# A change to a kernel

A Trainium2 kernel in raw Bass. Each change is traced through the code before it is run; then its result is given, and at the end why.

## The inputs

From the reference program:

~~~python
D_MODEL = 1024
BATCH = 1
SEQ = 256
DEPTH = 1
RET_HEADS = 4
RET_DK = 256
RET_DV = 512
RET_CHUNK = 128
RET_QK_W = RET_HEADS * RET_DK
RET_V_W = RET_HEADS * RET_DV
ATT_GROUPS = ((128, 1), (512, 4), (2048, 16))
N_ATT_GROUPS = len(ATT_GROUPS)
ATT_HEADS_PER_GROUP = 4
ATT_HEAD_DIM = 128
ATT_GROUP_W = ATT_HEADS_PER_GROUP * ATT_HEAD_DIM
N_ATT_HEADS = N_ATT_GROUPS * ATT_HEADS_PER_GROUP
REL_BUCKETS = 32
REL_MAX_DIST = 2048
D_FF = 4 * D_MODEL
N_BRANCHES = 2
RMS_EPS = 1e-6
GN_EPS = 1e-5
ROPE_BASE = 10000.0
IN_SIZES = ([RET_QK_W, RET_QK_W, RET_V_W, RET_V_W]
            + [ATT_GROUP_W] * (3 * N_ATT_GROUPS)
            + [D_MODEL] * N_BRANCHES)
IN_COLS = sum(IN_SIZES)
IN_OFFSETS = [sum(IN_SIZES[:i + 1]) for i in range(len(IN_SIZES) - 1)]
DEPTH_2 = 2
MLA_HEADS = 8
MLA_NOPE = 64
MLA_ROPE = 32
MLA_V = 64
MLA_Q_RANK = 256
MLA_KV_RANK = 128
Q_BLOCK = 128
POS_MAX_OFFSET = 4096
MLSTM_HEADS = 4
MLSTM_DH = 64
MLSTM_CHUNK = 64
M_INIT = -1e30
TOP_K = 2
def setup_inputs(seed=0):
    out = dict(first_inputs(seed))
    for name, value in second_inputs(seed + 1).items():
        if name != "x":
            out[name + "_2"] = value
    return out
def setup_inputs(seed=0):
    import zlib
    import numpy as np
    out = dict(_drawn_inputs(seed))
    spreads = {}
    factors = {'norm1_g': 3.435,
     'ret_gn_g': 5.767,
     'ret_gn_b': 5.675,
     'norm2_g': 2.747,
     'mla_q_norm_2': 8.0,
     'mla_kv_norm_2': 8.0,
     'mlstm_norm_2': 8.0,
     'ssd_conv_b_2': 8.0,
     'ssd_d_2': 8.0,
     'ssd_norm_2': 6.902,
     'router_group_b_2': 8.0,
     'router_expert_b_2': 7.161}
    for name, (base, spread) in spreads.items():
        noise = np.random.default_rng([zlib.crc32(name.encode()), seed]).standard_normal(out[name].shape)
        drawn = base * np.exp(spread * noise) if base else spread * noise
        out[name] = __import__('jax').numpy.asarray(drawn.astype(out[name].dtype))
    for name, factor in factors.items():
        out[name] = (out[name] * factor).astype(out[name].dtype)
    return out
~~~

## The kernel

This version passes the check below. Parts that the changes do not touch are left out, as marked.

~~~python
from contextlib import ExitStack
import concourse.bass as bass
import numpy as np
from concourse import mybir
F32 = mybir.dt.float32
F32R = mybir.dt.float32r
I32 = mybir.dt.int32
ALU = mybir.AluOpType
ACT = mybir.ActivationFunctionType
AX = mybir.AxisListType
P = 128
S = 256
TOK = S // P
D = 1024
KC = D // P
NT = 512
RH, RDK, RDV = 4, 256, 512
GROUPS = ((128, 1), (512, 4), (2048, 16))
AH, ADH = 4, 128
N_AH = len(GROUPS) * AH
BUCKETS, MAX_DIST = 32, 2048
# ... lines 22 to 33 left out
ROW_B, ROW_LO = 32, 64
NEG = -1e30
UNIT = 1024
SLOTS = 4
RAW = 8
PIECE = 2
UP = 4
# ... lines 41 to 43 left out
U_RET_IN = 0
# ... lines 45 to 49 left out
U_WO = U_ATT_OUT + 4
U_MLP = U_WO + 8
U_LAYERS = U_MLP + FF_TILES * 8
# ... lines 53 to 62 stand in the diff
def hidden_hi(e, q):
    return 4 * (e - 1) + 2 * q + 2
# ... lines 65 to 71 left out
PRE = 3
# ... lines 73 to 94 left out
T_H1 = 0
T_RET = T_H1 + 4
T_ATT = T_RET + 4 * RH
T_MERGE = T_ATT + 4
T_H2 = T_MERGE + 8
# ... lines 100 to 118 left out
HALVES = 2
# ... lines 120 to 139 left out
def head_at(p, after):
    q = p - after
# ... lines 142 to 148 stand in the diff
    return sum(k < n for k in DVE_LO)
def raw_slot(k):
    return k % (RAW - PIECE) if k < U_MIX else k % RAW
def raw_round(k):
    return k // (RAW - PIECE) + 1 if k < U_MIX else k // RAW + N_ADA - 1
def program(nc, A):
    ctx = ExitStack()
    with ctx:
# ... lines 157 to 160 left out
        def sem(name):
            return ctx.enter_context(nc.semaphore(name))
        w_raw = sb("w_raw", [P, RAW, UNIT])
        w_hi = sb("w_hi", [P, SLOTS, UNIT], F32R)
        w_lo = sb("w_lo", [P, SLOTS, UNIT], F32R)
        xT = sb("xT", [P, KC, 2, S], F32R)
        xT_hi, xT_lo = xT[:, :, 0, :], xT[:, :, 1, :]
# ... lines 168 to 170 left out
        x_sb = sb("x_sb", [P, TOK, D])
        mod = sb("mod", [P, 6 * D])
        ident = sb("ident", [P, P])
        with nc.sbuf_tensor("arena", [P, 20480], F32) as arena:
            pass
        arena_r = sb("arena_r", [P, 20480], F32R)
        scr = sb("scr", [P, 2, 384])
        sm = sb("sm", [P, 896])
        pos_i = sb("pos_i", [P, TOK], I32)
        og_i = sb("og_i", [P, EGROUPS + 1], I32)
        G = pb("G", [P, 2, NT])
# ... lines 182 to 195 stand in the diff
        lo_ready = sem("lo_ready")
        lo_dve = sem("lo_dve")
# ... lines 198 to 203 left out
        unit_used = sem("unit_used")
        t_ready = sem("t_ready")
        t_hi = sem("t_hi")
# ... lines 207 to 209 left out
        mod_sum = sem("mod_sum")
        mod_out = sem("mod_out")
# ... lines 212 to 214 left out
        bias_row = sem("bias_row")
        bias_rows_out = sem("bias_rows_out")
        sumsq_ready = sem("sumsq_ready")
        bias_stored = sem("bias_stored")
        h_ready = sem("h_ready")
# ... lines 220 to 273 left out
        t_lo = sem("t_lo")
        acc_ready = sem("acc_ready")
        ffn_h = sem("ffn_h")
        tab_split = sem("tab_split")
        onehot_round = sem("onehot_round")
        decay_loaded = sem("decay_loaded")
        scale_sum = sem("scale_sum")
        scale_out = sem("scale_out")
        ada_summed = sem("ada_summed")
        rope_done = sem("rope_done")
        rs_out = sem("rs_out")
        rs_ready = sem("rs_ready")
        acc_free = sem("acc_free")
# ... lines 287 to 333 left out
        qkT = arena[:, 12288:16384].rearrange("p (c s) -> p c s", s=S)
        W = arena[:, 16384:18432]
# ... lines 336 to 349 stand in the diff
        var = [sm[:, 16 + t:17 + t] for t in range(TOK)]
        ccol, csil = sm[:, 0:8], sm[:, 8:16]
# ... lines 352 to 453 left out
            return AC[:, 2 * tile_i + b, :].rearrange("p (c n) -> p c n", n=P)
        def spans(d):
# ... lines 456 to 463 stand in the diff
            def piece(at, s):
                src = A["w_stream"][at] if isinstance(at, int) else A["w_stream"][bass.ds(at, 1), :, :].rearrange("o p n -> p (o n)")
                sp.dma_start(w_raw[:, s * PIECE:(s + 1) * PIECE, :].rearrange("p u n -> p (u n)"), src).then_inc(raw_landed[s], 16)
            def lows_done(n):
                if n <= U_JOINED:
                    sp.wait_ge(lo_ready, n - of_dve(n))
                    if of_dve(n):
                        sp.wait_ge(lo_dve, of_dve(n))
                else:
# ... lines 473 to 504 stand in the diff
            sp.dma_start(inv_row, A["inv_freq"].partition_broadcast(P)).then_inc(pos_loaded, 16)
            sp.dma_start(pos_i[:, :], A["pos_col"]).then_inc(pos_loaded, 16)
            for r in range(1, U_MIX // (RAW - PIECE)):
                for s in range(2 if r == 1 else 0, n_ring):
                    if s == n_ring - 1:
                        sp.wait_ge(ada_used, ADA_FIRST + PIECE * r)
# ... lines 511 to 513 left out
                if r == 2:
                    sp.dma_start(arena[:, 18432:19968], A["const1"][:, 0:1536]).then_inc(decay_loaded, 16)
            for s in range(n_ring):
                if s == n_ring - 1:
                    sp.wait_ge(ada_used, ADA_FIRST + (N_ADA - 2) * KC)
                else:
                    sp.wait_ge(lo_ready, U_MIX - (RAW - PIECE) + PIECE * (s + 1))
# ... lines 521 to 525 left out
            def expert_piece(at, s):
                src = A["w_expert"][bass.ds(at, 1), :, :].rearrange("o p n -> p (o n)")
                sp.dma_start(w_raw[:, s * PIECE:(s + 1) * PIECE, :].rearrange("p u n -> p (u n)"), src).then_inc(raw_landed[s], 16)
            for l in range(LAYERS):
# ... lines 530 to 536 left out
                def first_units(at):
                    for u, done_sem in enumerate((unit_landed, raw_landed[0])):
                        src = A["w_expert"][bass.ds(at, 1), :, u * UNIT:(u + 1) * UNIT].rearrange("o p n -> p (o n)")
                        sp.dma_start(w_raw[:, u, :], src).then_inc(done_sem, 16)
# ... lines 541 to 556 left out
            for t in range(TOK):
                for b in range(HALVES):
                    cols = slice(b * NT, (b + 1) * NT)
                    sp.wait_ge(x_ready, HALVES * (LAYERS * TOK + t) + b + 1)
                    sp.dma_start(A["out"][0, t * P:(t + 1) * P, cols], x_sb[:, t, cols]).then_inc(out_stored, 16)
            sp.wait_ge(out_stored, 16 * TOK * HALVES)
        @block.gpsimd
        def _(pool):
            pool.memset(mod[:, 2 * D:], 0.0).then_inc(mod_cleared_b, 1)
            def lo(n, k, width):
                raw = raw_slot(n + k) if isinstance(n, int) else k % RAW
                pool.wait_ge(hi_ready, n + (k + 1))
                for a in range(0, UNIT, width):
                    cols = slice(a, a + width)
# ... lines 571 to 576 left out
            pool.wait_ge(bias_in_loaded, 32)
# ... lines 578 to 587 stand in the diff
                lo_round(i * RAW, UNIT // 2)
# ... lines 589 to 616 left out
        def _(act):
# ... lines 618 to 629 left out
            def his(a, b, n=0):
                for k in range(a, b):
                    hi(n, k)
# ... lines 633 to 652 left out
            def square(at, t, c):
                act.wait_ge(res_ready, at + HALVES * t + c + 1)
                act.activation(h_sb[:, t, c * NT:(c + 1) * NT], x_sb[:, t, c * NT:(c + 1) * NT], ACT.Square,
                               accum_out=ssq[:, HALVES * t + c:HALVES * t + c + 1]).then_inc(sumsq_ready, 1)
            def turn_hi_x(n, t, amid=None):
                for b in range(2):
                    if b == 1 and amid:
                        amid()
                    act.wait_ge(t_ready, n + b + 1)
                    act.activation(xT_hi[:, 4 * b:4 * b + 4, t * P:(t + 1) * P],
                                   T[:, b, :].rearrange("p (c n) -> p c n", n=P), ACT.Copy).then_inc(t_hi, 1)
            def activate(n_done):
                act.wait_ge(unit_used, n_done)
                act.activation(tile(0), G[:, :, :], ACT.Relu).then_inc(act_out, 1)
            def hidden_half(e, q):
                act.wait_ge(unit_used, done(U_MLP + UP + 8 * (e - 1) + 2 * (q + 1)))
                act.activation(hid_half[q], hid_banks(q)[:, :, S:], ACT.Copy).then_inc(hidden_act, 1)
            def hidden_round(e, q):
# ... lines 671 to 677 stand in the diff
            act.dma_start(tab[0:BUCKETS, :], A["rel_bias"]).then_inc(bias_in_loaded, 16)
            act.wait_ge(mod_cleared_b, 1)
# ... lines 680 to 712 stand in the diff
                def turned(q, tk):
                    act.wait_ge(rqk_ready, 2 * q + tk + 1)
# ... lines 715 to 727 stand in the diff
                    turned(q, tk)
                if 6 <= j < 6 + RH:
                    h = j - 6
                    act.wait_ge(ro_ready, h + 1)
                    act.activation(tile(h), AC[:, 2:4, :], ACT.Copy).then_inc(ro_out, 1)
                    his(U_RET_IN + UP * (j + 2), U_RET_IN + UP * (j + 2) + 1)
                    root(R_GN + h, sm[:, 32 + 2 * h:34 + 2 * h])
                if 8 <= j < N_RET_IN:
# ... lines 736 to 742 stand in the diff
                    return
                flat = A["rel_scratch"].rearrange("h p n -> h (p n)")[g * AH:(g + 1) * AH, :]
                for t, (c0, n) in enumerate(((0, P), (P, S))):
                    a = S - 1 - t * P
                    src = flat[:, a:a + P * (2 * S - 1)].rearrange("h (p n) -> p h n", n=2 * S - 1)[:, :, 0:n]
                    act.dma_start(rel[g][:, :, c0:c0 + n], src).then_inc(rel_loaded[g], 16)
            down_his(0, U_RET_OUT, T_RET, 2 * RH, load_bias)
            his(U_ATT_IN + SLOTS, POS0 - UP + SLOTS)
            for p in range(-UP, N_POS):
# ... lines 752 to 754 left out
                if k is not None:
# ... lines 756 to 758 left out
                    act.activation(a_e[:, k % 2, 0:P], scr[:, k % 2, 0:P], ACT.Exp, bias=anm[:, 2 * k:2 * k + 1],
                                   accum_out=aden[:, 2 * k:2 * k + 1])
                    act.activation(a_e[:, k % 2, P:384], scr[:, k % 2, P:384], ACT.Exp, bias=anm[:, 2 * k + 1:2 * k + 2],
                                   accum_out=aden[:, 2 * k + 1:2 * k + 2]).then_inc(ae_ready, 1)
# ... lines 763 to 1069 left out
        def _(pe):
            def mm3(out, xh, xl, wh, wl, start, stop):
                pe.matmul(out, xh, wh, start=start, stop=False)
                pe.matmul(out, xh, wl, start=False, stop=False)
                return pe.matmul(out, xl, wh, start=False, stop=stop)
            def low_half(n, k):
                if not isinstance(n, int) or n + k >= U_JOINED:
                    pe.wait_ge(lo_ready, n + (k + 1))
                elif k in DVE_LO:
                    pe.wait_ge(lo_dve, of_dve(k + 1))
                else:
                    pe.wait_ge(lo_ready, k + 1 - of_dve(k))
# ... lines 1082 to 1130 left out
            def up_normed(n, k, banks, tn, src, ready, at, turned=None, busy=(0, 0), late=0, width=NT):
                def half(t, u):
                    if u % (UP // HALVES) == 0:
                        pe.wait_ge(t_lo, tn + 2 * t + u // (UP // HALVES) + 1)
                turn_x(tn, 0, src, ready, at, busy)
                if turned:
                    turned()
                for u in range(UP):
                    if u == UP - 1:
                        turn_x(tn + 2, 1, src, ready, at + HALVES)
                        keep_busy(AC[:, 0, :], late)
                    half(0, u)
                    up_tile(n, k, u, 0, banks, None, width)
                for u in range(UP):
                    half(1, u)
                    up_tile(n, k, u, 1, banks, None, width)
# ... lines 1147 to 1193 left out
            def down_pairs(n, k, t, src, pairs, before=None, tail=True, tail4=None):
                for q in range(pairs + 1):
# ... lines 1196 to 1205 left out
                    if q >= 1:
                        pe.wait_ge(t_lo, t + 2 * q)
# ... lines 1208 to 1211 left out
            def hidden_up(e):
                for u in range(UP):
# ... lines 1214 to 1217 left out
                    elif u == 2:
                        pe.wait_ge(t_lo, T_MLP + TOK)
                    pe.wait_ge(lo_ready, k + 1)
                    bank, s = hid_banks(q)[:, b, :], k % SLOTS
                    for c in range(KC):
                        w = slice(c * P, (c + 1) * P)
                        pe.matmul(bank.rearrange("p (x n) -> p x n", x=2), w_hi[:, s, w], xT[:, c, :, :], start=c == 0, stop=False)
# ... lines 1225 to 1261 stand in the diff
                    pe.wait_ge(rope_done, j + 1)
                    if n >= 2:
# ... lines 1264 to 1276 left out
            def ret_out(h):
                b, v = h % 2, tile(4 + h)
                pe.wait_ge(rs_out, h + 1)
                if h >= 1:
                    pe.wait_ge(ro_out, h)
# ... lines 1282 to 1313 stand in the diff
                        pe.wait_ge(g_free, G_CREDIT + (j - 1 if j != 4 else 2))
                    else:
                        pe.wait_ge(rg_gated, j - 9)
                    up(0, U_RET_IN + j * UP, (G, AC)[j % 2])
# ... lines 1318 to 1377 left out
            pe.wait_ge(ao_out, N_AH)
# ... lines 1379 to 1385 left out
                pe.wait_ge(merged_ready, q // 2 + 1)
            down_pairs(0, U_ATT_OUT, T_ATT, lambda q: tile(0)[:, :, q * 256:(q + 1) * 256], 2, att_head)
# ... lines 1388 to 1394 stand in the diff
            hidden_up(1)
            down(0, U_MLP + 2 * UP, 4, True, False)
            for e in range(1, FF_TILES):
                k, y_hi, y_lo = U_MLP + 8 + 8 * e, hid_hi[e % 2], hid_lo[e % 2]
# ... lines 1399 to 1801 left out
        def _(dve):
# ... lines 1803 to 1812 left out
            def lo_x_half(n, t, b):
                dve.wait_ge(t_hi, n + b + 1)
                chunks, s = slice(4 * b, 4 * b + 4), slice(t * P, (t + 1) * P)
# ... lines 1816 to 1831 left out
            def half(c):
                return slice(c * NT, (c + 1) * NT)
# ... lines 1834 to 1840 left out
            def rms_var(at, t):
# ... lines 1842 to 1844 left out
                dve.tensor_scalar(var[t], var[t], 1.0 / D, 1e-6, ALU.mult, ALU.add).then_inc(var_ready, 1)
# ... lines 1846 to 1851 left out
            def read_tile(dst, banks, n_done):
                dve.wait_ge(unit_used, n_done)
# ... lines 1854 to 1858 left out
            def scaled(t, c, A1, dst):
                dve.scalar_tensor_tensor(dst, x_sb[:, t, half(c)], var[t], A1[:, half(c)], ALU.mult, ALU.mult)
            def shifted(t, c, sh, src):
                dve.tensor_tensor(h_sb[:, t, half(c)], src, mod[:, sh * D + c * NT:sh * D + (c + 1) * NT], ALU.add).then_inc(h_ready, 1)
            def dve_lo(i):
# ... lines 1864 to 1879 stand in the diff
                for s in range(s0, s1):
                    q = (i * KC + s) // PIECE - 2 * (RAW // PIECE)
                    raw = RAW - PIECE + s % PIECE
                    dve.wait_ge(raw_landed[raw // PIECE], 16 * (q + 2))
                    dve.scalar_tensor_tensor(m, w_raw[:, raw, :], csil[:, s:s + 1], m, ALU.mult, ALU.add).then_inc(ada_used, 1)
                    dep()
                if s1 == KC:
                    dve.memset(sm[:, 892:893], 0.0).then_inc(ada_summed, 1)
            dve.memset(mod[:, 0:2 * D], 0.0).then_inc(mod_cleared_a, 1)
            dve.memset(sm[:, 892:893], 0.0).then_inc(unit_used, SLOTS)
# ... lines 1890 to 1899 left out
            dve.tensor_copy(tab_hi, tab)
            dep()
# ... lines 1902 to 1932 stand in the diff
                dve.wait_ge(unit_used, done(ret_tile_end(j)))
# ... lines 1934 to 1954 left out
            def group_norm(h):
                o, cols = tile(h), slice(h * RDV, (h + 1) * RDV)
# ... lines 1957 to 1991 left out
            dve.wait_ge(decay_loaded, 16)
# ... lines 1993 to 1999 stand in the diff
            ret_in_tile(7)
# ... lines 2001 to 2014 left out
            dve.wait_ge(unit_used, done(U_JOINED))
            dve.memset(sm[:, 893:894], 0.0).then_inc(lo_ready, len(DVE_LO))
# ... lines 2017 to 2085 left out
            def acc_wait(n, n_done, t, c):
                if (t, c) != (TOK - 1, HALVES - 1):
                    dve.wait_ge(acc_ready, n + HALVES * t + c + 1)
                else:
                    dve.wait_ge(unit_used, n_done)
# ... lines 2091 to 2102 left out
            def gated_residual(g, t, c):
                tmp = AC_tok[:, t, half(c)]
# ... lines 2105 to 2111 stand in the diff
                gated_residual(g, t, c)
            def scaled_and_shifted(t):
                for c in range(HALVES):
                    scaled(t, c, norm2_row, AC_tok[:, t, half(c)])
# ... lines 2116 to 2668 left out
def weight_stream(a):
# ... lines 2670 to 2680 left out
    for l in range(LAYERS):
# ... lines 2682 to 2696 left out
        we = a["router_expert_w_2"][l].transpose(1, 0, 2).reshape(D, EXPERTS)
        router = np.concatenate([a["router_group_w_2"][l], we], axis=1)
        affine = np.concatenate([a[k][l].reshape(KC, P).T for k in ("ln1_g_2", "ln1_b_2")], axis=1)
        router = np.concatenate([router.reshape(KC, P, -1).transpose(1, 0, 2).reshape(P, -1), affine], axis=1)
# ... lines 2701 to 2708 stand in the diff
    units = np.concatenate([ada[:first], mixed.reshape(-1, PIECE, P, UNIT), units[n_first:]], axis=0)
    return by_piece(units)
def by_piece(units):
    return np.ascontiguousarray(units.reshape(-1, PIECE, P, UNIT).transpose(0, 2, 1, 3)).reshape(-1, P, PIECE * UNIT)
# ... lines 2713 to 2715 left out
        both = np.concatenate([a["expert_w_gate_2"][l], a["expert_w_up_2"][l]], axis=2)
        for w, down in zip(both, a["expert_w_down_2"][l]):
            parts += [up_units(w), down_units(down)]
    return by_piece(np.concatenate(parts, axis=0))
def bucket_of(dist):
    exact = BUCKETS // 2
    d = np.maximum(dist, 1).astype(np.float32)
    scale = np.float32(np.log(MAX_DIST / exact))
    large = exact + (np.log(d / np.float32(exact)) / scale * np.float32(BUCKETS - exact)).astype(np.int32)
    return np.where(dist < exact, dist, np.minimum(large, BUCKETS - 1))
def shape_constants():
# ... lines 2727 to 2732 left out
    half = RDK // 2
# ... lines 2734 to 2759 left out
def kernel(**inputs):
# ... lines 2761 to 2763 left out
    arrays = shape_constants()
    arrays["w_stream"] = weight_stream(a)
    arrays["w_expert"] = expert_pieces(a)
    arrays["slot_iota"] = np.arange(1, S + 1, dtype=np.float32)
# ... lines 2768 to 2776 stand in the diff
                            ("ln1_g_2", "ln1_b_2", "ln2_g_2", "ln2_b_2", "mla_q_norm_2", "mla_kv_norm_2", "mlstm_gate_bias_2",
                             "ssd_dt_bias_2", "ssd_a_log_2", "ssd_d_2", "ssd_norm_2", "mlstm_norm_2", "router_group_b_2",
                             "router_expert_b_2")]) for l in range(LAYERS)]
    arrays["rows2"] = np.stack(rows + rows[-1:])
# ... lines 2781 to 2783 left out
    arrays = {n: np.ascontiguousarray(v) for n, v in arrays.items()}
    nc = bacc.Bacc("TRN2", target_bir_lowering=False, num_devices=1)
    A = {n: nc.dram_tensor(n, v.shape, mybir.dt.from_np(v.dtype), kind="ExternalInput").ap() for n, v in arrays.items()}
    A["rel_scratch"] = nc.dram_tensor("rel_scratch", (N_AH, P + 1, NT), F32, kind="Internal").ap()
    A["out"] = nc.dram_tensor("out", a["x"].shape, F32, kind="ExternalOutput").ap()
# ... lines 2789 to 2791 left out
~~~

## The check

Each version is built for the chip and then run in the instruction-level simulator with its race detector on. The run must end, and the outputs must be finite and agree with the reference within bounds. A version can fail by a data race, a semaphore race, a deadlock, NaN or inf, wrong values, a read of memory that it has not written, or a refusal by the build. The simulator fills memory that was never written with NaN and refuses most reads of bytes that still belong to an earlier tile.

## Change 1, to the kernel above

~~~diff
--- before.py
+++ after.py
@@ -53,10 +53,12 @@
 ADA_ORDER = (1, 0, 2, 3, 4, 5)
 N_ADA = len(ADA_ORDER)
 U_MIX = 16 * 6
-ADA_DVE = (range(0, KC), range(3, KC))
-ADA_PE = range(0, 3)
-ADA_FIRST = sum(len(r) for r in ADA_DVE)
-DVE_LO = [U_RET_IN, U_RET_IN + 2 * SLOTS] + [U_RET_IN + UP * j - 1 for j in (11, 12, 13)]
+QUARTERS = 4
+QC = KC // QUARTERS
+QW = 2 * QC * P
+ADA_FIRST = QUARTERS * KC
+N_SUMMED = QUARTERS - 2
+DVE_LO = [U_RET_IN, U_RET_IN + 10] + [U_RET_IN + UP * j - 1 for j in (11, 12, 13)]
 U_JOINED = U_ATT_FIRST + UP
 def half_out(e, q):
     return 4 * (e - 1) + 2 * q + 1
@@ -142,7 +144,7 @@
     g, h = q // PER_GROUP, q % PER_GROUP // 2
     return g * AH + h if q >= 0 and q % 2 == 0 and g < len(GROUPS) and h < AH else None
 def first_unit(j, u):
-    return U_RET_IN + 2 * PRE * (u // 2) + 2 * j + u % 2
+    return U_RET_IN + PRE * u + j
 def ret_tile_end(j):
     return first_unit(j, UP - 1) + 1 if j < PRE else U_RET_IN + (j + 1) * UP
 def of_dve(n):
@@ -182,14 +184,14 @@
         AC = pb("AC", [P, 4, NT])
         T = pb("T", [P, 2, NT])
         AC_tok = AC[:, :, :].rearrange("p (t c) n -> p t (c n)", t=TOK)
-        half_landed = [sem("half_landed%d" % q) for q in range(KC // PIECE)]
+        quarter_landed = [sem("quarter_landed%d" % q) for q in range(2 * 2)]
         raw_landed = [sem("raw_landed%d" % s) for s in range(RAW // PIECE)]
         c_loaded = sem("c_loaded")
         mod_cleared_a = sem("mod_cleared_a")
         ada_b_loaded = sem("ada_b_loaded")
         ada_used = sem("ada_used")
         x_loaded = sem("x_loaded")
-        norm1_loaded = sem("norm1_loaded")
+        rstd_done = sem("rstd_done")
         ident_loaded = sem("ident_loaded")
         cst_loaded = sem("cst_loaded")
         pos_loaded = sem("pos_loaded")
@@ -336,14 +338,18 @@
         decay = arena[:, 18432:19968].rearrange("p (h n) -> p h n", h=RH)
         cosR = arena[:, 19968:20224].rearrange("p (t n) -> p t n", t=TOK)
         sinR = arena[:, 20224:20480].rearrange("p (t n) -> p t n", t=TOK)
-        half_home = [arena[:, a:a + UNIT] for a in (0, 1024, 12288, 13312, 14336, 15360, 2048, 5120)]
-        mod1 = mod[:, 0:2 * D].rearrange("p (c v n) -> p c v n", c=HALVES, v=2)
+        quarter_home = [w_raw[:, a:a + PIECE, :].rearrange("p u n -> p (u n)") for a in (4, 6)]
+        quarter_home += [arena[:, a:a + PIECE * UNIT] for a in (12288, 14336, 7680, 9728, 1536, 3584)]
+        mod1 = mod[:, 0:QUARTERS * QW].rearrange("p (q n) -> p q n", q=QUARTERS)
+        xs = W.rearrange("p (t n) -> p t n", t=TOK)
+        h_full = arena[:, 11776:12288]
+        a_col, s_col, g_col = [sm[:, a:a + KC] for a in (336, 344, 352)]
         onehot = arena[0:BUCKETS + 1, 0:1536].rearrange("p (g n) -> p g n", g=len(GROUPS))
-        onehot_r = arena_r[0:BUCKETS + 1, 13312:14848].rearrange("p (g n) -> p g n", g=len(GROUPS))
-        tab_hi, tab_lo = [arena_r[0:BUCKETS + 1, a:a + N_AH] for a in (14848, 14848 + N_AH)]
+        onehot_r = arena_r[0:BUCKETS + 1, 18432:19968].rearrange("p (g n) -> p g n", g=len(GROUPS))
+        tab_hi, tab_lo = [arena_r[0:BUCKETS + 1, a:a + N_AH] for a in (5632, 5632 + N_AH)]
         tab = sm[0:BUCKETS + 1, 480:480 + N_AH]
-        row_banks = [T[:, 0, :], T[:, 1, :]] + [AC[:, b, :] for b in range(2)]
-        bias_vec = arena[:, 6144:12288].rearrange("p (h n) -> p h n", h=N_AH)
+        row_banks = [AC[0:AH, 1 + g, :] for g in range(len(GROUPS))]
+        bias_vec = arena[0:AH, 6144:7680].rearrange("p (g n) -> p g n", g=len(GROUPS))
         h_sb = arena[:, 3072:5120].rearrange("p (t n) -> p t n", t=TOK)
         ones_col = sm[:, 894:895]
         norm2_row = arena[:, 12288:13312]
@@ -456,8 +462,10 @@
             return ((0, 0, S), (1, P, S)) if d == 0 else ((0, 0, P), (1, 0, S))
         def done(n):
             return n + SLOTS
-        def turn_bank(c, t):
-            return (AC[:, 2 + t, :], T[:, t, :])[c]
+        def turn_bank(q):
+            return T[:, q % 2, :]
+        def sum_cols(q):
+            return T[:, (q + 1) % 2, 0:2 * QC]
         turned_at = {2: (0,), 3: (1,), 4: (2, 3)}
         @block.sync
         def _(sp):
@@ -473,32 +481,31 @@
                     sp.wait_ge(lo_ready, n)
             n_ring = RAW // PIECE
             sp.dma_start(ccol, A["c_col"]).then_inc(c_loaded, 16)
-            for s in range(n_ring):
-                piece(s, s)
-                if s == 0:
-                    sp.wait_ge(mod_cleared_a, 1)
-                    sp.dma_start(mod[0:1, 0:2 * D], A["b_ada"][:, 0:2 * D]).then_inc(ada_b_loaded, 16)
-                if s == 1:
-                    sp.dma_start(x_sb[:, :, :], A["x"].rearrange("b (t p) d -> p (b t) d", p=P)).then_inc(x_loaded, 16)
-            sp.dma_start(W[:, 0:D], A["norm1_g"].partition_broadcast(P)).then_inc(norm1_loaded, 16)
+            sp.dma_start(x_sb[:, :, :], A["x"].rearrange("b (t p) d -> p (b t) d", p=P)).then_inc(x_loaded, 16)
+            piece(0, 2)
+            sp.wait_ge(mod_cleared_a, 1)
+            sp.dma_start(mod[0:1, 0:2 * D], A["b_ada"][:, 0:2 * D]).then_inc(ada_b_loaded, 16)
+            piece(1, 3)
+            sp.dma_start(g_col, A["norm1_g"]).then_inc(ident_loaded, 16)
             sp.dma_start(ident[:, :], A["identity"]).then_inc(ident_loaded, 16)
-            def first_weights(s):
-                sp.wait_ge(ada_used, PIECE * (s + 1))
-                piece(2 * n_ring + s, s)
-            def second_half(q):
-                for s in range(PIECE):
-                    sp.dma_start(half_home[PIECE * q + s], A["w_stream"][n_ring + q][:, s * UNIT:(s + 1) * UNIT]).then_inc(half_landed[q], 16)
-            sp.wait_ge(onehot_round, len(GROUPS))
-            second_half(0)
-            first_weights(0)
-            first_weights(1)
-            sp.wait_ge(bias_row, N_AH)
-            for q in range(1, KC // PIECE):
-                second_half(q)
-            first_weights(2)
-            for s in range(2):
-                lows_done(PIECE * (s + 1))
-                piece(3 * n_ring + s, s)
+            def first_units(s):
+                for u in range(PIECE):
+                    sp.dma_start(w_raw[:, s * PIECE + u, :], A["w_stream"][2 * n_ring + s][:, u * UNIT:(u + 1) * UNIT]).then_inc(raw_landed[s], 16)
+            def quarter(q):
+                for h in range(2):
+                    sp.dma_start(quarter_home[2 * q + h], A["w_stream"][2 * q + h]).then_inc(quarter_landed[2 * (q % 2) + h], 16)
+            first_units(0)
+            first_units(1)
+            quarter(1)
+            sp.wait_ge(ada_used, KC // 2)
+            piece(2 * n_ring + 2, 2)
+            quarter(2)
+            lows_done(PIECE)
+            piece(3 * n_ring, 0)
+            sp.wait_ge(ada_used, 2 * KC)
+            quarter(3)
+            lows_done(2 * PIECE)
+            piece(3 * n_ring + 1, 1)
             sp.dma_start(arena[:, 19968:20480], A["const1"][:, 1536:2048]).then_inc(cst_loaded, 16)
             sp.wait_ge(ada_used, KC)
             piece(3 * n_ring - 1, n_ring - 1)
@@ -578,10 +585,6 @@
             for g in range(len(GROUPS)):
                 pool.tensor_copy(onehot_r[:, g, :], onehot[:, g, :]).then_inc(onehot_round, 1)
             for k in range(U_MIX):
-                if k == 1:
-                    pool.wait_ge(h_ready, TOK)
-                if k == 7:
-                    pool.wait_ge(h_ready, HALVES * TOK)
                 if k not in DVE_LO:
                     lo(0, k, UNIT // 2)
             with pool.Fori(U_MIX // RAW, U_ATT_OUT // RAW) as i:
@@ -671,7 +674,7 @@
                 act.wait_ge(hidden_dve, hidden_ready(e, q))
                 act.activation(hid_hi[e % 2][:, 2 * q:2 * q + 2, :], hid[q], ACT.Copy).then_inc(hidden_act, 1)
             def mod_rows(i):
-                act.wait_ge(mod_sum, i + 1)
+                act.wait_ge(mod_sum, i - 1)
                 v = ADA_ORDER[i]
                 act.activation(mod[:, v * D:(v + 1) * D].rearrange("p (b n) -> p b n", b=2), G[:, :, :], ACT.Copy).then_inc(mod_out, 1)
             act.dma_start(onehot, A["onehot"]).then_inc(bias_in_loaded, 16)
@@ -680,33 +683,36 @@
             act.dma_start(mod[0:1, 2 * D:], A["b_ada"][:, 2 * D:]).then_inc(ada_b2_loaded, 16)
             act.wait_ge(c_loaded, 16)
             act.activation(csil, ccol, ACT.Silu).then_inc(c_ready, 1)
-            for h in range(N_AH):
-                act.wait_ge(bias_row, h + 1)
-                act.activation(bias_vec[:, h, :], row_banks[h % len(row_banks)], ACT.Copy).then_inc(bias_rows_out, 1)
             act.wait_ge(x_loaded, 16)
             for t in range(TOK):
-                i = act.activation(h_sb[:, t, :], x_sb[:, t, :], ACT.Square, accum_out=sm[:, 16 + t:17 + t])
+                i = act.activation(xs[:, t, :], x_sb[:, t, :], ACT.Square, accum_out=sm[:, 16 + t:17 + t])
             i.then_inc(sumsq_ready, 1)
             root(0, sm[:, 16:18])
-            def half_rows(c, shift, scale):
-                act.wait_ge(scale_sum, c + 1)
-                act.activation(mod1[:, c, 1, :], scale, ACT.Copy).then_inc(scale_out, 1)
-                act.wait_ge(mod_sum, c + 1)
-                act.activation(mod1[:, c, 0, :], shift, ACT.Copy).then_inc(mod_out, 1)
-            def turned_half(c):
-                for t in range(TOK):
-                    act.wait_ge(t_ready, T_H1 + HALVES * c + t + 1)
-                    act.activation(xT_hi[:, 4 * c:4 * c + 4, t * P:(t + 1) * P],
-                                   turn_bank(c, t).rearrange("p (c n) -> p c n", n=P), ACT.Copy).then_inc(t_hi, 1)
-            half_rows(0, AC[:, 2, :], AC[:, 3, :])
-            act.wait_ge(ident_loaded, 16)
+            act.wait_ge(rstd_done, 1)
+            for t in range(TOK):
+                act.activation(xs[:, t, :], x_sb[:, t, :], ACT.Copy, scale=var[t]).then_inc(h_ready, HALVES)
+            def turned_quarter(q):
+                act.wait_ge(t_ready, T_H1 + q + 1)
+                act.wait_ge(scale_out, q + 1)
+                for i in range(QC):
+                    c = QC * q + i
+                    o = act.activation(xT_hi[:, c, :], turn_bank(q)[:, i * S:(i + 1) * S], ACT.Identity,
+                                       bias=s_col[:, c:c + 1], scale=a_col[:, c:c + 1])
+                o.then_inc(t_hi, 1)
             his(U_RET_IN, U_RET_IN + 1)
-            turned_half(0)
-            his(U_RET_IN + 1, U_RET_IN + 2 * SLOTS)
-            half_rows(1, T[:, 0, :], T[:, 1, :])
-            act.wait_ge(bias_rows_out, N_AH)
-            act.dma_start(A["rel_scratch"][:, 0:P, :].rearrange("h p n -> p h n"), bias_vec).then_inc(bias_stored, 16)
-            turned_half(1)
+            turned_quarter(0)
+            his(U_RET_IN + 1, U_RET_IN + 2)
+            for g in range(len(GROUPS)):
+                act.wait_ge(bias_row, g + 1)
+                act.activation(bias_vec[:, g, :], row_banks[g], ACT.Copy).then_inc(bias_rows_out, 1)
+            his(U_RET_IN + 2, U_RET_IN + PRE + 2)
+            for q in range(1, QUARTERS):
+                turned_quarter(q)
+                his(U_RET_IN + PRE * q + 2, U_RET_IN + min(PRE * (q + 1) + 2, PRE * UP - 1))
+            act.wait_ge(bias_rows_out, len(GROUPS))
+            for g in range(len(GROUPS)):
+                act.dma_start(A["rel_scratch"][g * AH:(g + 1) * AH, 0:P, :],
+                              bias_vec[:, g, :].unsqueeze(1).to_broadcast([AH, P, NT])).then_inc(bias_stored, 16)
             for j in range(1, N_RET_IN + 1):
                 early = 1 if 7 <= j < 7 + RH else 0
                 copies = [(q, tk) for q in turned_at.get(j, ()) for tk in range(TOK)]
@@ -715,13 +721,13 @@
                     act.activation(qkT[:, 4 * q:4 * (q + 1), tk * P:(tk + 1) * P],
                                    T[:, tk, :].rearrange("p (c n) -> p c n", n=P), ACT.Copy).then_inc(rqk_out, 1)
                 last = U_RET_IN + UP * (j + 2)
-                his(U_RET_IN + UP * (j + 1) + early, last - 1)
+                his(U_RET_IN + max(UP * (j + 1) + early, PRE * UP - 1), last - 1)
                 if len(copies) > TOK:
                     for q, tk in copies[:TOK]:
                         turned(q, tk)
                 his(last - 1, last)
                 if j == 5:
-                    act.wait_ge(h_ready, HALVES * TOK)
+                    act.wait_ge(t_lo, T_H1 + QUARTERS)
                     act.dma_start(mod[:, 0:2048], A["gn_g"].partition_broadcast(P)).then_inc(gn_loaded, 16)
                     act.dma_start(W, A["gn_b"].partition_broadcast(P)).then_inc(gn_loaded, 16)
                 for q, tk in copies[-TOK:]:
@@ -736,7 +742,7 @@
                     act.wait_ge(unit_used, done(U_RET_IN + UP * (j + 1)))
                     act.activation(tile(j), (G, AC)[j % 2][:, 0:2, :], ACT.Silu).then_inc(rg_gated, 1)
             act.wait_ge(y_ready, RH)
-            act.wait_ge(bias_stored, 16)
+            act.wait_ge(bias_stored, 16 * len(GROUPS))
             def load_bias(q):
                 g = q // 2
                 if q % 2 or g >= len(GROUPS):
@@ -1225,37 +1231,37 @@
                         i = pe.matmul(bank[:, 0:S], w_lo[:, s, w], xT_hi[:, c, :], start=False, stop=c == KC - 1)
                     i.then_inc(unit_used, 1)
             pe.wait_ge(tab_split, 1)
-            def bias_row_of(h):
-                if h >= len(row_banks):
-                    pe.wait_ge(bias_rows_out, h - len(row_banks) + 1)
-                pe.wait_ge(onehot_round, h // AH + 1)
+            def bias_rows_of(g):
+                pe.wait_ge(onehot_round, g + 1)
                 for half_tab in (tab_hi, tab_lo):
-                    i = pe.matmul(row_banks[h % len(row_banks)], half_tab[:, h:h + 1].to_broadcast([BUCKETS + 1, P]), onehot_r[:, h // AH, :],
+                    i = pe.matmul(row_banks[g], half_tab[:, g * AH:(g + 1) * AH], onehot_r[:, g, :],
                                   start=half_tab is tab_hi, stop=half_tab is tab_lo)
                 i.then_inc(bias_row, 1)
             def mod_sums(i):
                 v = ADA_ORDER[i]
-                pe.wait_ge(ada_summed, i + 1)
-                if i:
-                    pe.wait_ge(mod_out, i)
+                pe.wait_ge(ada_summed, N_SUMMED + i + 1)
+                if i > 2:
+                    pe.wait_ge(mod_out, i - 2)
                 for b in range(2):
                     k = pe.matmul(G[:, b, :], ones_col.to_broadcast([P, P]), mod[:, v * D + b * NT:v * D + (b + 1) * NT], start=True, stop=True)
                 k.then_inc(mod_sum, 1)
-            def half_chunk(s, shift, scale):
-                pe.wait_ge(half_landed[s // PIECE], 16 * PIECE)
-                for v, out in ((1, scale), (0, shift)):
-                    pe.matmul(out, csil[:, s:s + 1].to_broadcast([P, P]), half_home[s][:, v * NT:(v + 1) * NT], start=s == ADA_PE[0], stop=False)
-            def half_sums(c, shift, scale):
-                pe.wait_ge(ada_summed, c + 1)
-                for v, out, done_sem in ((1, scale, scale_sum), (0, shift, mod_sum)):
-                    pe.matmul(out, ones_col.to_broadcast([P, P]), mod1[:, c, v, :], start=c == 0, stop=True).then_inc(done_sem, 1)
-            for h in range(N_AH):
-                bias_row_of(h)
-            for k in range(2):
-                pe.matmul(G[:, 1, :], ones_col.to_broadcast([P, P]), csil[:, 0:1].to_broadcast([P, NT]), start=True, stop=True)
-            pe.wait_ge(bias_rows_out, N_AH)
-            half_sums(0, AC[:, 2, :], AC[:, 3, :])
-            half_chunk(0, T[:, 0, :], T[:, 1, :])
+            def quarter_turn(q):
+                for i in range(QC):
+                    for t in range(TOK):
+                        c = QC * q + i
+                        o = pe.transpose(turn_bank(q)[:, i * S + t * P:i * S + (t + 1) * P], xs[:, t, c * P:(c + 1) * P], ident[:, :])
+                o.then_inc(t_ready, 1)
+            def quarter_sums(q):
+                pe.wait_ge(ada_summed, q + 1)
+                for i in range(2 * QC):
+                    o = pe.matmul(sum_cols(q)[:, i:i + 1], mod1[:, q, i * P:(i + 1) * P], ones_col, start=True, stop=True)
+                o.then_inc(scale_sum, 1)
+            for g in range(len(GROUPS)):
+                bias_rows_of(g)
+            pe.wait_ge(ident_loaded, 32)
+            pe.wait_ge(h_ready, HALVES * TOK)
+            quarter_turn(0)
+            quarter_sums(0)
             def ret_turn(j):
                 for tk in range(TOK):
                     n = 2 * j + tk
@@ -1282,32 +1288,24 @@
                 pe.matmul(AC[:, 2, :], scr[:, b, 0:P], v[:, 0, :], start=True, stop=True)
                 pe.matmul(AC[:, 3, :], scr[:, b, P:S], v[:, 0, :], start=True, stop=False)
                 pe.matmul(AC[:, 3, :], scr[:, b, S:S + P], v[:, 1, :], start=False, stop=True).then_inc(ro_ready, 1)
-            pe.wait_ge(ident_loaded, 16)
-            pe.wait_ge(bias_rows_out, N_AH)
             pre_banks = (G, AC[:, 0:2, :], AC[:, 2:4, :])
-            for c in range(HALVES):
-                for t in range(TOK):
-                    pe.wait_ge(h_ready, TOK * c + t + 1)
-                    for q in range(4):
-                        i = pe.transpose(turn_bank(c, t)[:, q * P:(q + 1) * P], h_sb[:, t, c * NT + q * P:c * NT + (q + 1) * P], ident[:, :])
-                    i.then_inc(t_ready, 1)
+            for u in range(QUARTERS):
+                pe.wait_ge(t_lo, T_H1 + u + 1)
                 for j in range(PRE):
-                    for u in (2 * c, 2 * c + 1):
-                        k = first_unit(j, u)
-                        if (c, j, u) == (0, 0, 1):
-                            for s in (1, 2):
-                                half_chunk(s, T[:, 0, :], T[:, 1, :])
-                        if (c, j, u) == (0, PRE - 1, 1):
-                            half_sums(1, T[:, 0, :], T[:, 1, :])
-                        low_half(0, k)
-                        for t in range(TOK):
-                            if j == 0 and u == 2 * c:
-                                pe.wait_ge(t_lo, T_H1 + TOK * c + t + 1)
-                            for q in range(2):
-                                ch, w = 2 * u + q, slice(q * NT, (q + 1) * NT)
-                                i = mm3(pre_banks[j][:, t, :], xT_hi[:, ch, t * P:(t + 1) * P], xT_lo[:, ch, t * P:(t + 1) * P],
-                                        w_hi[:, k % SLOTS, w], w_lo[:, k % SLOTS, w], ch == 0, ch == KC - 1)
-                        i.then_inc(unit_used, 1)
+                    k = first_unit(j, u)
+                    if u == 0 and j == 1:
+                        pe.wait_ge(bias_rows_out, len(GROUPS))
+                    low_half(0, k)
+                    for t in range(TOK):
+                        for q in range(QC):
+                            ch, w = QC * u + q, slice(q * NT, (q + 1) * NT)
+                            i = mm3(pre_banks[j][:, t, :], xT_hi[:, ch, t * P:(t + 1) * P], xT_lo[:, ch, t * P:(t + 1) * P],
+                                    w_hi[:, k % SLOTS, w], w_lo[:, k % SLOTS, w], ch == 0, ch == KC - 1)
+                        if t == 0 and j == PRE - 1 and u + 1 < QUARTERS:
+                            quarter_sums(u + 1)
+                    i.then_inc(unit_used, 1)
+                    if j == 0 and u + 1 < QUARTERS:
+                        quarter_turn(u + 1)
             for j in range(PRE - 1, N_RET_IN):
                 if j >= PRE:
                     if j < 10:
@@ -1388,7 +1386,7 @@
             pe.wait_ge(merged_ready, HALVES)
             down_pairs(0, U_WO, T_MERGE, lambda q: tile(10 + q // 2)[:, :, q % 2 * 256:(q % 2 + 1) * 256], 4, merged_head)
             mod_sums(5)
-            up_normed(0, U_MLP, G, T_H2, h_sb, h_ready, HALVES * TOK, lambda: pe.wait_ge(mod_out, N_ADA), (2, 3))
+            up_normed(0, U_MLP, G, T_H2, h_sb, h_ready, HALVES * TOK, lambda: pe.wait_ge(mod_out, N_ADA - 2), (2, 3))
             keep_busy(T[:, 0, :], 15)
             pe.wait_ge(ffn_h, 1)
             turn(T_MLP, tile(1), 4)
@@ -1864,16 +1862,14 @@
                 k = DVE_LO[i]
                 dve.wait_ge(hi_ready, k + 1)
                 dve.tensor_tensor(w_lo[:, k % SLOTS, :], w_raw[:, raw_slot(k), :], w_hi[:, k % SLOTS, :].bitcast(F32), ALU.subtract).then_inc(lo_dve, 1)
-            def ada_half(c):
-                m = mod[:, c * D:(c + 1) * D]
-                for s in ADA_DVE[c]:
-                    if c == 0:
-                        dve.wait_ge(raw_landed[s // PIECE], 16)
-                    else:
-                        dve.wait_ge(half_landed[s // PIECE], 16 * PIECE)
-                    dve.scalar_tensor_tensor(m, half_home[s] if c else w_raw[:, s, :], csil[:, s:s + 1], m, ALU.mult, ALU.add).then_inc(ada_used, 1)
+            def ada_quarter(q, h):
+                dve.wait_ge(quarter_landed[2 * (q % 2) + h] if q else raw_landed[2 + h], 32 if q == 3 else 16)
+                for s in range(KC // 2):
+                    dve.scalar_tensor_tensor(mod1[:, q, :], quarter_home[2 * q + h][:, s * QW:(s + 1) * QW],
+                                             csil[:, h * KC // 2 + s:h * KC // 2 + s + 1], mod1[:, q, :], ALU.mult, ALU.add).then_inc(ada_used, 1)
                     dep()
-                dve.memset(sm[:, 892:893], 0.0).then_inc(ada_summed, 1)
+                if h == 1:
+                    dve.memset(sm[:, 892:893], 0.0).then_inc(ada_summed, 1)
             def ada(i, s0, s1):
                 v = ADA_ORDER[i]
                 m = mod[:, v * D:(v + 1) * D]
@@ -1902,31 +1898,32 @@
             dve.tensor_tensor(tab_lo, tab, tab_hi.bitcast(F32), ALU.subtract).then_inc(tab_split, 1)
             dve.wait_ge(c_ready, 1)
             dve.wait_ge(ada_b_loaded, 16)
-            ada_half(0)
+            ada_quarter(0, 0)
             dve.wait_ge(sumsq_ready, 1)
             rstd(0, sm[:, 16:18], 1.0 / D, 1e-6)
-            dve.wait_ge(norm1_loaded, 16)
-            def first_normed(c):
-                A1 = W[:, half(c)]
-                dve.wait_ge(scale_out, c + 1)
-                dve.scalar_tensor_tensor(A1, mod1[:, c, 1, :], 1.0, A1, ALU.add, ALU.mult)
-                dep()
-                for t in range(TOK):
-                    scaled(t, c, W[:, 0:D], h_sb[:, t, half(c)])
-                dep()
-                dve.wait_ge(mod_out, c + 1)
-                for t in range(TOK):
-                    dve.tensor_tensor(h_sb[:, t, half(c)], h_sb[:, t, half(c)], mod1[:, c, 0, :], ALU.add).then_inc(h_ready, 1)
-                if c == 0:
-                    dve_lo(0)
-                for t in range(TOK):
-                    dve.wait_ge(t_hi, T_H1 + TOK * c + t + 1)
-                    chunks, s = slice(4 * c, 4 * c + 4), slice(t * P, (t + 1) * P)
-                    dve.tensor_tensor(xT_lo[:, chunks, s], turn_bank(c, t).rearrange("p (c n) -> p c n", n=P),
-                                      xT_hi[:, chunks, s].bitcast(F32), ALU.subtract).then_inc(t_lo, 1)
-            first_normed(0)
-            ada_half(1)
-            first_normed(1)
+            dve.memset(sm[:, 892:893], 0.0).then_inc(rstd_done, 1)
+            ada_quarter(0, 1)
+            dve.wait_ge(ident_loaded, 32)
+            def turned_quarter(q):
+                cols = slice(QC * q, QC * (q + 1))
+                dve.wait_ge(scale_sum, q + 1)
+                dve.scalar_tensor_tensor(a_col[:, cols], sum_cols(q)[:, QC:2 * QC], 1.0, g_col[:, cols], ALU.add, ALU.mult)
+                dve.tensor_copy(s_col[:, cols], sum_cols(q)[:, 0:QC]).then_inc(scale_out, 1)
+                dep()
+                for i in range(QC):
+                    c = QC * q + i
+                    dve.tensor_scalar(h_full[:, i * S:(i + 1) * S], turn_bank(q)[:, i * S:(i + 1) * S],
+                                      a_col[:, c:c + 1], s_col[:, c:c + 1], ALU.mult, ALU.add)
+                dep()
+                dve.wait_ge(t_hi, T_H1 + q + 1)
+                dve.tensor_tensor(xT_lo[:, cols, :], h_full.rearrange("p (c n) -> p c n", n=S),
+                                  xT_hi[:, cols, :].bitcast(F32), ALU.subtract).then_inc(t_lo, 1)
+            dve_lo(0)
+            turned_quarter(0)
+            for q in range(1, QUARTERS):
+                for h in range(2):
+                    ada_quarter(q, h)
+                turned_quarter(q)
             dve_lo(1)
             dve.wait_ge(cst_loaded, 16)
             def rotate(j):
@@ -1993,7 +1990,7 @@
             decayed(0)
             decayed(1)
             ada_piece(4)
-            dve.wait_ge(bias_stored, 16)
+            dve.wait_ge(bias_stored, 16 * len(GROUPS))
             ret_in_tile(6)
             group_norm(0)
             decayed(2)
@@ -2105,7 +2102,7 @@
                 dve.tensor_tensor(tmp, tmp, mod[:, g * D + c * NT:g * D + (c + 1) * NT], ALU.mult)
                 dep()
                 dve.tensor_tensor(x_sb[:, t, half(c)], x_sb[:, t, half(c)], tmp, ALU.add).then_inc(res_ready, 1)
-            dve.wait_ge(mod_out, N_ADA - 1)
+            dve.wait_ge(mod_out, N_ADA - 3)
             norm_scale(4, norm2_row, norm2_loaded)
             def next_residual(g, n, n_done, t, c):
                 acc_wait(n, n_done, t, c)
@@ -2701,8 +2698,9 @@
         parts.append(padded(router[None], UNIT))
     units = np.concatenate(parts, axis=0).reshape(-1, RAW, P, UNIT)
     ada = a["w_ada"][0].reshape(KC, P, N_ADA, D).transpose(2, 0, 1, 3)[list(ADA_ORDER)]
-    halves = a["w_ada"][0].reshape(KC, P, N_ADA, HALVES, NT)[:, :, 0:2].transpose(3, 0, 1, 2, 4).reshape(HALVES, KC, P, D)
-    ada = np.concatenate([halves, ada[2:]], axis=0)
+    quarters = a["w_ada"][0].reshape(KC, P, N_ADA, QUARTERS, QC * P)[:, :, 0:2].transpose(3, 0, 1, 2, 4)
+    quarters = quarters.reshape(QUARTERS, KC // 2, 2, P, QW).transpose(0, 1, 3, 2, 4).reshape(-1, KC, P, UNIT)
+    ada = np.concatenate([quarters, ada[2:]], axis=0)
     units, ada = units.reshape(-1, PIECE, P, UNIT), ada.reshape(-1, PIECE, P, D)
     first, n_first = 2 * RAW // PIECE, U_MIX // PIECE
     mixed = np.concatenate([units[:n_first].reshape(-1, RAW // PIECE - 1, PIECE, P, UNIT), ada[first:, None]], axis=1)
@@ -2768,9 +2766,10 @@
     arrays["c_col"] = a["c"].reshape(KC, P).T
     arrays["x"] = a["x"]
     arrays["rel_bias"] = a["rel_bias"]
-    first_b = a["b_ada"][:, 0:2 * D].reshape(-1, 2, HALVES, NT).transpose(0, 2, 1, 3).reshape(-1, 2 * D)
+    first_b = a["b_ada"][:, 0:2 * D].reshape(-1, 2, QUARTERS, QC * P).transpose(0, 2, 1, 3).reshape(-1, 2 * D)
     arrays["b_ada"] = np.concatenate([first_b, a["b_ada"][:, 2 * D:]], axis=1)
-    for name, src in (("norm1_g", "norm1_g"), ("norm2_g", "norm2_g"), ("norm_f_g", "norm_f_g"), ("gn_g", "ret_gn_g"), ("gn_b", "ret_gn_b")):
+    arrays["norm1_g"] = a["norm1_g"].reshape(KC, P).T
+    for name, src in (("norm2_g", "norm2_g"), ("norm_f_g", "norm_f_g"), ("gn_g", "ret_gn_g"), ("gn_b", "ret_gn_b")):
         arrays[name] = a[src].reshape(-1)
     arrays["pos_col"] = a["positions_2"].reshape(TOK, P).T
     rows = [np.concatenate([a[n][l].reshape(-1) for n in
~~~

### Trace

1. The diff, hunk by hunk.
   - Constants: quarters replace halves (`QC`=2, `QW`=512, `ADA_FIRST`=32, `N_SUMMED`=2). `DVE_LO`'s second entry goes from 8 to 10, and `first_unit` becomes `PRE*u+j`.
   - Semaphores: four `quarter_landed` replace four `half_landed`; `rstd_done` replaces `norm1_loaded`.
   - Buffers: `quarter_home`, `xs`, `h_full`, `a_col/s_col/g_col`, `onehot_r`, `tab_hi/lo`, `row_banks`, `bias_vec`; PSUM `turn_bank`, `sum_cols` in T.
   - SP: a new opening load sequence. Pool: two `h_ready` waits go.
   - ACT: normalised copies into `xs`, `turned_quarter`, three bias rows, three bias stores, regrouped `his`.
   - PE: M=4 bias matmuls, `quarter_turn`, `quarter_sums`, a new first loop.
   - DVE: `ada_quarter`, `turned_quarter`; the `mod_out` and `bias_stored` thresholds change.
   - Host: quarter packing of `w_ada` and `b_ada`; `norm1_g` becomes a [128,8] column.

2. Does the packing match the reader? Each quarter has KC=8 blocks of 512 columns (256 shift, 256 scale). The reshape puts two blocks in one unit and two units in one piece, so piece 2q+h holds chunks 4h..4h+3. DVE reads `[:, s*QW:(s+1)*QW]` with `csil` column 4h+s. `sum_cols` 0:2 are shift and 2:4 scale, as `s_col` and `a_col` take them. `ada[:first]` is eight pieces, four quarters of two. The values match.

3. Can a load overwrite unread bytes? `quarter_home[0:2]` are raw slots 4..7.
   - `piece(2*n_ring + 2, 2)` waits `ada_used`≥4, the four updates of (q0,h0). The load into slots 6,7 waits ≥8.
   - Quarter 1 is at 12288:16384, quarter 2 at 7680:11776, quarter 3 at 1536:5632. `bias_vec` is 6144:7680, the tables start at 5632, `h_full` is 11776:12288, `xs` 16384:18432, `onehot_r` 18432:19968. These are disjoint.
   - `decay` is loaded over `onehot_r` after an `ada_used`≥34 or later wait. DVE reaches that only behind `t_ready` values that PE raises after the bias matmuls.

4. Are load semaphores shared in flight? Quarters 1 and 3 share entries 2 and 3. SP issues quarter 3 only after `ada_used`≥16, which follows DVE's waits for 16 in quarter 1; quarter 3 then waits 32. Two DMAs of `first_units(0)` raise `raw_landed[0]` to 32, the total the old two pieces gave. The line in `hi` that waits is left out; `raw_round(0)`=1 fits 32. `ident_loaded` reaches 32 and both printed waits ask 32.

5. Does any order deadlock? ACT does hi 0, quarter 0, hi 1, bias rows, hi 2..4, quarter 1, hi 5..7, quarter 2, hi 8..10, quarter 3, then j=1 does 11.
   - Hi 4 presumably needs unit 0 used. Unit 0 needs `t_lo`≥1 and `dve_lo(0)`, both earlier.
   - Sums for quarter 1 come inside unit 2, whose hi 2 precedes ACT's quarter 1. Hi 7 needs unit 3, which needs only quarter 1's `t_lo`.
   - Hi 10 needs unit 6, reached after quarter 2. Sums for quarter 3 come in unit 8. `dve_lo(1)` for unit 10 follows quarter 3 and waits hi 10, already issued.
   - Raw slot 0 for unit 6 is refilled after lows 0 and 1, before SP waits `ada_used`≥16. No cycle appears.

6. Counters.
   - `ada_used` ends the opening at 4*2*4=32=`ADA_FIRST`. `ada_summed` is 4 there, so `mod_sums(2)` asks 2+2+1=5.
   - `mod_sum` gives 1 for i=2, and `mod_rows` asks i-1=1. `mod_out` totals 4=`N_ADA - 2`.
   - `h_ready` gets 2+2 from ACT, as the old total of 4. `t_ready`, `t_hi`, `t_lo` each total 4=`T_RET`. Three bias stores make 48, which both waits ask.

7. New operands. `a_col` reads one PSUM tensor and one SBUF tensor, which is legal. `sum_cols` columns each have their own start, and the PSUM page says a start clears bits and not data, so earlier columns survive. The `dep()` after `scale_out` separates `a_col` from its use as a scalar. `h_full` is followed by `dep()` before the subtraction. The zero-step broadcast is on the DMA source, which the Trainium skill allows.

8. Does PE overwrite a T bank too early? Turn 0 is in T0, sums 0 in T1. Turn 1 writes T1 after `t_lo`≥1, which follows the reads of both banks. Sums 1 write T0 under the same wait. Turn 2 writes T0 after `t_lo`≥2, which follows DVE's read of sums 1; sums 2 go to T1, also released by then. The remaining trips repeat this. PE is ordered.

9. Are ACT and DVE ordered with each other on T? ACT does:
   `act.wait_ge(t_ready, T_H1 + q + 1)`, `act.wait_ge(scale_out, q + 1)`, then `act.activation(xT_hi[:, c, :], turn_bank(q)...)`.
   DVE raises `scale_out` on the `s_col` copy, goes through `dep()`, then runs `dve.tensor_scalar(h_full..., turn_bank(q)...)`. Its `dve.wait_ge(t_hi, T_H1 + q + 1)` comes only after these reads.
   For q=0 both engines read T[:,0,0:256] and T[:,0,256:512], all 128 partitions, both released at about the same instant by `scale_out`=1. Nothing orders them in either direction. The same holds in T1 for q=1, T0 for q=2 and T1 for q=3.

10. Could that be harmless because both only read? The PSUM page of the Trainium skill says no. Two different engines on one bank and one 32-partition quadrant collide, ScalarE read with VectorE read included, even at disjoint columns; the chip does not arbitrate and readers mostly get wrong data. The removed `first_normed` waited `t_hi` before it read `turn_bank(c, t)`, so its engines took turns. That order is lost. Whether the detector counts two reads is not shown, though the check names a bank conflict as a data race.

11. Other places. `bias_rows_out`≥3 precedes the first write of AC at j=1; j=0 uses G only. `gn_g` over `mod1` and `gn_b` over `xs` wait `t_lo`≥4, after the last sums and transposes. Whether `sm` columns 336:360 are free, and whether `weight_stream` orders units by `first_unit`, lie in left-out lines.

12. Packing, loads, counts and progress close. The unordered ACT and DVE reads of one T bank remain, in each of the four quarters, on almost any schedule since one semaphore releases both. The forecast is a PSUM bank conflict, first met in quarter 0; the doubt is whether a read against a read is reported.

Verdict before the run: it fails with a data race (chance of passing: 40 in 100).

### Result

The version failed with a data race.

~~~text
PsumBankConflict: PSUM bank conflict (core 0): DVE READ(T) and the earlier Activation READ(T) both use PSUM bank 6, partitions 0-31, and nothing orders them: the earlier instruction is Activation instruction #12 and engine DVE is only synchronized with Activation instructions through #10.
Prior Instruction I-1890 : ACT Activation out=[dt.float32r@xT_set+512:[[4096, 128], [1, 256]]] in=[dt.float32@T_set+256:[[1024, 128], [1, 256]], dt.float32@sm_set+345:[[896, 128], [1, 1]], dt.float32@sm_set+337:[[896, 128], [1, 1]], 0] func=ActivationFunctionType.Identity  update:S[t_hi]++1
Current Instruction I-11609 : DVE TensorScalarPtr out=[dt.float32@arena_set+11776:[[20480, 128], [1, 256]]] in=[dt.float32@T_set:[[1024, 128], [1, 256]], dt.float32@sm_set+336:[[896, 128], [1, 1]], dt.float32@sm_set+344:[[896, 128], [1, 1]]] op0=AluOpType.mult reverse0=False op1=AluOpType.add reverse1=False apply_transpose=False is_tensor_scalar_addr=False is_scalar_tensor_tensor=False is_tensor_tensor_scan=False negate_second_output=False 
~~~

## Trying a fix

Step 9 found this: in quarter 0, Activation #12 (`T_set+256`, raising `t_hi`) and the DVE `tensor_scalar` into `arena_set+11776` read bank 6, with DVE synchronized only through #10. DVE must wait for `t_hi` before that loop; all four quarters share the function.

~~~diff
--- before.py
+++ after.py
@@ -1911,4 +1911,5 @@
                 dve.tensor_copy(s_col[:, cols], sum_cols(q)[:, 0:QC]).then_inc(scale_out, 1)
                 dep()
+                dve.wait_ge(t_hi, T_H1 + q + 1)
                 for i in range(QC):
                     c = QC * q + i
@@ -1916,5 +1917,4 @@
                                       a_col[:, c:c + 1], s_col[:, c:c + 1], ALU.mult, ALU.add)
                 dep()
-                dve.wait_ge(t_hi, T_H1 + q + 1)
                 dve.tensor_tensor(xT_lo[:, cols, :], h_full.rearrange("p (c n) -> p c n", n=S),
                                   xT_hi[:, cols, :].bitcast(F32), ALU.subtract).then_inc(t_lo, 1)
~~~

`t_hi` rises on ACT's last read of the quarter's bank, so DVE's reads follow both activations. No cycle is added: ACT needs `scale_out`, which DVE raises before the wait, and the moved reads raise nothing. No count changes, and the wait still precedes the subtraction that reads `xT_hi`. The doubt is a second fault behind the first: the use of `sm` columns 336:360, or the left-out waits for `raw_landed` and unit slots. Chance of passing: 82 in 100.

The patched version passed the check.

The pass confirms that waiting for `t_hi` ahead of the `tensor_scalar` loop cures the conflict; the patched version was not run on a chip. "DVE must wait for `t_hi`" is too strong: ACT could instead wait until DVE's reads end. The patch gives up the overlap of the two engines' reads in each quarter. The doubt stated with this try rested on left-out lines, and the run showed no fault there.

## Why change 1 failed

The PSUM page of the Trainium skill gives the rule: two engines may not be unordered on one bank and quadrant, even as readers of different columns. Before the change, DVE waited for `t_hi` before it read `turn_bank(c, t)`. By that page, overlapping reads raise `PSUM_COLLISION` on a chip, and colliding readers mostly get wrong data (not run).

The trace in hindsight. Step 9 decided it and step 10 gave the rule. Step 9's "both released at about the same instant by `scale_out`=1" is false: only ACT waits for `scale_out`; DVE passes its own `dep()`, whose body is not printed. Step 12 repeats it in "one semaphore releases both". Step 5's "needs only quarter 1's `t_lo`" is false as well: unit 3 also calls `low_half(0, k)`. Step 10's "the check names a bank conflict as a data race" is false: the printed check lists a data race but does not mention bank conflicts. The result settles step 10's doubt: the detector does report a read against a read. Steps 4, 5 and 11 leaned on left-out lines: the `raw_landed` wait in `hi`, the slot wait, the `sm` columns and the unit order. The patched version passed with all of these unchanged.

To carry over. When a change lets two of TensorE, ScalarE and VectorE access one PSUM bank in the same 32-partition quadrant, check that waits order the two accesses, a read against a read included, even if their columns are disjoint.
